# A change to a kernel

A Trainium2 kernel in raw Bass. Each change is traced through the code before it is run; then its result is given, and at the end why.

## The inputs

From the reference program:

~~~python
D_MODEL = 1024
BATCH = 1
SEQ = 2048
DEPTH = 1
N_MIXERS = 2
NORM_EPS = 1e-6
GLA_HEADS = 4
GLA_DK = D_MODEL // 2
GLA_DV = D_MODEL
GLA_DK_HEAD = GLA_DK // GLA_HEADS
GLA_DV_HEAD = GLA_DV // GLA_HEADS
GLA_RANK = 16
GLA_TAU = 16.0
GLA_CHUNK = 64
GLA_IN = 2 * GLA_DK + GLA_DV + GLA_RANK + GLA_DV
DSW_HEADS = 16
DSW_HEAD_DIM = D_MODEL // DSW_HEADS
DSW_WIDTH = DSW_HEADS * DSW_HEAD_DIM
DSW_GROUPS = ((128, 1), (512, 4), (2048, 16))
N_GROUPS = len(DSW_GROUPS)
DSW_IN = N_GROUPS * 3 * DSW_WIDTH + DSW_WIDTH
REL_BUCKETS = 32
REL_MAX_DIST = 2048
CTX_LEN = 256
GRID_W = 64
D_MIX = D_MODEL
D_ATTN = D_MIX // 2
D_CONV = D_MIX - D_ATTN
HEAD_DIM = 64
N_Q_HEADS = D_ATTN // HEAD_DIM
N_KV_HEADS = 2
GROUP = N_Q_HEADS // N_KV_HEADS
ROPE_AXIS_DIM = HEAD_DIM // 2
ROPE_THETA = 10000.0
Q_BLOCK = 128
CONV_WIDTH = 31
CONV_PAD = (CONV_WIDTH - 1) // 2
EPS = 1e-6
Q_LO, Q_HI = 0, D_ATTN
K_LO, K_HI = Q_HI, Q_HI + N_KV_HEADS * HEAD_DIM
D_IN = ZC_HI
def setup_inputs(seed=0):
    out = dict(first_inputs(seed))
    for name, value in second_inputs(seed + 1).items():
        if name != "x":
            out[name + "_2"] = value
    return out
def setup_inputs(seed=0):
    import zlib
    import numpy as np
    out = dict(_drawn_inputs(seed))
    spreads = {}
    factors = {'ctx_2': 8.0,
     'b_mod_2': 4.063,
     'norm_w_2': 3.521,
     'q_norm_w_2': 8.0,
     'k_norm_w_2': 8.0,
     'conv_b_2': 8.0,
     'conv_ln_w_2': 4.416,
     'conv_ln_b_2': 8.0,
     'b_pw_2': 8.0}
    for name, (base, spread) in spreads.items():
        noise = np.random.default_rng([zlib.crc32(name.encode()), seed]).standard_normal(out[name].shape)
        drawn = base * np.exp(spread * noise) if base else spread * noise
        out[name] = __import__('jax').numpy.asarray(drawn.astype(out[name].dtype))
    for name, factor in factors.items():
        out[name] = (out[name] * factor).astype(out[name].dtype)
    return out
~~~

## The kernel

This version passes the check below. Parts that the changes do not touch are left out, as marked.

~~~python
from contextlib import ExitStack
import numpy as np
import concourse.bass as bass
from concourse import mybir
F32 = mybir.dt.float32
F32R = mybir.dt.float32r
U32 = mybir.dt.uint32
ALU = mybir.AluOpType
ACT = mybir.ActivationFunctionType
AX_X = mybir.AxisListType.X
ds = bass.ds
P = 128
SEQ, D = 2048, 1024
KT = D // P
TB = 512
NB = SEQ // TB
NT = TB // P
EPS = 1e-6
UP = 1
# ... lines 20 to 41 left out
def pools(nc, ctx, phase):
    def sb(name, shape, dt=F32):
        return ctx.enter_context(nc.sbuf_tensor(f"{phase}_{name}", shape, dt))
    def ps(name, shape, dt=F32):
        return ctx.enter_context(nc.psum_tensor(f"{phase}_{name}", shape, dt))
    made = []
    starters = (nc.sync, nc.scalar, nc.vector, nc.gpsimd, nc.tensor)
    def sem(name):
        made.append(nc.alloc_semaphore(f"{phase}_{name}"))
        starters[len(made) % len(starters)].sem_inc(made[-1], UP)
        return made[-1]
    ctx.callback(lambda: clear(nc, made))
    return sb, ps, sem
def modulation(nc, d, keep):
    with ExitStack() as ctx:
        sb, ps, sem = pools(nc, ctx, "mod")
# ... lines 58 to 62 left out
        ps_cols = ps("ps_cols", [P, P])
# ... lines 64 to 71 stand in the diff
            sem("cols_made"), sem("cols_copied"), sem("tanh_made"), sem("silu_made"))
# ... lines 73 to 83 stand in the diff
        nc.all_engine_barrier()
        with nc.Block() as block:
            @block.sync
            def _(sp):
                for n in range(NS):
                    if n >= SLOTS:
# ... lines 90 to 106 stand in the diff
                        for half in range(2):
                            act.dma_start(vrows[at:at + 1, 64 * half:64 * half + 64],
                                          d[name].rearrange("(r c) -> r c", r=1)).then_inc(rows_landed, 16)
                    else:
                        act.dma_start(vrows[at:at + n, :], d[name].rearrange("(r c) -> r c", c=P)).then_inc(rows_landed, 16)
# ... lines 112 to 127 stand in the diff
            @block.tensor
            def _(pe):
# ... lines 130 to 133 left out
                for n in range(NS):
# ... lines 135 to 137 left out
                    for k in range(KT):
                        g = k % GROUPS
# ... lines 140 to 145 stand in the diff
                    pe.matmul(ps_mod[:, j:j + 1], rows[:, P * j:P * (j + 1)], group_sum[:, 0:1], start=True, stop=True)
                pe.drain().then_inc(mods_made, 1)
            @block.vector
            def _(dve):
# ... lines 150 to 154 left out
                dve.scalar_tensor_tensor(csil[:], ctan[:], 1.0, cols[:, 0:24], ALU.add, ALU.mult).then_inc(mod_step, 1)
# ... lines 156 to 174 stand in the diff
    dve.scalar_tensor_tensor(t, t, -0.5, y, ALU.mult, ALU.mult).then_inc(step, 1)
    dve.wait_ge(step, UP + n + 2)
    dve.scalar_tensor_tensor(y, t, 1.5, y, ALU.add, ALU.mult).then_inc(step, 2)
SMALL_STEPS = 14
def small_rsqrt(dve, y, v, t, step, n):
    dve.tensor_scalar(t.bitcast(U32), v.bitcast(U32), 1, None, ALU.logical_shift_right).then_inc(step, 1)
    dve.wait_ge(step, UP + n + 1)
    dve.tensor_scalar(y.bitcast(U32), t.bitcast(U32), -1.0, float(0x5f3759df), ALU.mult, ALU.add).then_inc(step, 1)
    for i in range(3):
        dve.wait_ge(step, UP + n + 2 + 4 * i)
        newton_rsqrt(dve, y, v, t, step, n + 2 + 4 * i)
def gla_block(nc, d, keep):
    NPROJ = 24
    NW = NPROJ + KT
    PER = NT
# ... lines 190 to 195 left out
    with ExitStack() as ctx:
        sb, ps, sem = pools(nc, ctx, "gla")
        cols, modv, gains, ident = keep["cols"], keep["modv"], keep["gains"], keep["ident"]
        def col(name):
            at, n = VROWS[name]
# ... lines 201 to 209 stand in the diff
        eb = sb("eb", [P, GLA_H, TB])
        tmp = sb("tmp", [P, 6, TB])
        w_raw = keep["w_raw"]
        w_hi, w_lo = keep["w_hi"][0:3], keep["w_lo"][0:3]
        w2_hi, w2_lo = keep["w_hi"][3], keep["w_lo"][3]
        glr_raw, w_alpha, sel, reset, ones = (keep[n] for n in ("glr_raw", "w_alpha", "sel", "reset", "ones"))
# ... lines 216 to 219 left out
        dec = sb("dec", [P, GLA_H, 2])
# ... lines 221 to 227 stand in the diff
        A = ps("bank_a", [P, TB])
        KV = ps("bank_kv", [P, TB])
# ... lines 230 to 243 stand in the diff
        w2_rounded, w2_rest, w2_kept = sem("w2_rounded"), sem("w2_rest"), sem("w2_kept")
# ... lines 245 to 248 left out
        dif, exps, qs_dve, qs_pool = sem("dif"), sem("exps"), sem("qs_dve"), sem("qs_pool")
        a_done, kd_done, kdt_copied, at_done = sem("a_done"), sem("kd_done"), sem("kdt_copied"), sem("at_done")
        kv, smid, snew, o_done = sem("kv"), sem("smid"), sem("snew"), sem("o_done")
# ... lines 252 to 259 stand in the diff
# ... lines 260 to 262 left out
        u_early, pair_early = keep["u_early"], keep["pair_early"]
# ... lines 264 to 268 left out
        mod_bank, mod_at = T[1], O[:, 0, 0:6 * KT].rearrange("p (j v) -> p j v", v=2)
        slab_landed = [sem(f"slab_landed{i}") for i in range(2)]
        rows_clear, slab_used, row_copied, row_turned, mod_step = (
# ... lines 272 to 278 stand in the diff
            return slice(P * t, P * (t + 1))
        nc.all_engine_barrier()
        with nc.Block() as block:
            @block.sync
            def _(sp):
# ... lines 284 to 333 left out
                for b in range(NB):
                    for j in range(NW):
# ... lines 336 to 343 left out
# ... lines 344 to 357 stand in the diff
# ... lines 358 to 411 left out
            def _(pe):
                def gemm(group, s, banks=G, first_wait=None, between=None):
# ... lines 414 to 419 left out
                    for k in range(KT):
                        if k == BETWEEN_AT and between is not None:
                            between()
                        if first_wait is not None:
                            pe.wait_ge(first_wait[0], UP + first_wait[1] + k + 1)
                        for n, (w, a) in enumerate(((hi, a_hi), (hi, a_lo), (lo, a_hi))):
# ... lines 426 to 440 stand in the diff
                def sum_squares_of_h(b):
                    pe.wait_ge(u_added, UP + (b + 1) * (KT - 1))
                    pe.wait_ge(tv, UP + b + 1)
                    pe.matmul(O[:, 0, :], ones[:], xr[:, 2, :], start=True, stop=True).then_inc(u_sum, 1)
# ... lines 445 to 500 left out
                def transpose_o(b, t):
# ... lines 502 to 504 left out
                    for half in range(2):
# ... lines 506 to 517 stand in the diff
                            last = pe.matmul(T[0][0:RANK, :], w[:, k, :], a[:, k, :], start=(k == 0 and n == 0),
# ... lines 519 to 551 left out
                    for t in range(PER):
                        unit(b, t)
                        for i in range(2):
# ... lines 555 to 559 left out
                            ahead = i == 1 and t + 1 < PER
# ... lines 561 to 564 left out
# ... lines 565 to 583 stand in the diff
                    n = group * 4 + s + 1
                    if n < NW:
# ... lines 586 to 589 left out
                        act.activation(w_hi[n % 3][:], w_raw[n % 2][:], ACT.Copy).then_inc(w_rounded, 1)
                    m = later_tile((n - 1) // NW, (n - 1) % NW)
                    if m is not None:
# ... lines 593 to 616 stand in the diff
                    act.wait_ge(tln, UP + b + 1)
# ... lines 618 to 623 stand in the diff
                def root_of_h(b):
                    act.wait_ge(u_ms, UP + b + 1)
                    act.activation(u_root, u_mean, ACT.Ln).then_inc(u_ln, 1)
# ... lines 627 to 646 left out
                for n in range(2):
# ... lines 648 to 657 stand in the diff
                    act.activation(glr_t[:], T[0][0:RANK, :], ACT.Copy).then_inc(glr_copied, 1)
# ... lines 659 to 665 stand in the diff
# ... lines 666 to 738 left out
                    def square_x1(c):
                        act.wait_ge(x1, UP + b * 8 + c + 1)
                        if c >= 2:
                            act.wait_ge(sq_added, UP + b * (KT - 1) + max(c - 2, 1))
# ... lines 743 to 776 stand in the diff
                    dve.wait_ge(trs0, UP + b + 1)
                    newton_rsqrt(dve, eb[:, 1, :], eb[:, 0, :], eb[:, 2, :], trs_step, b * 4)
# ... lines 779 to 844 left out
                for b in range(0, NB):
# ... lines 846 to 913 left out
                    def add_squares(c):
                        dve.wait_ge(sq, UP + b * 8 + c + 1)
                        if c == 1:
                            dve.wait_ge(exps, UP + (b + 1) * PER * 5)
                        else:
                            dve.wait_ge(sq_added, UP + b * (KT - 1) + c - 1)
# ... lines 920 to 934 stand in the diff
# ... lines 935 to 937 left out
                dve.wait_ge(x1, UP + 8 * NB)
HD, NQH, NKV = 64, 8, 2
KEYS, CTX = SEQ + 256, 256
TAPS, PAD = 31, 15
LAG = 16
# ... lines 943 to 952 left out
        sb, ps, sem = pools(nc, ctx, "proj")
        cols, modv, gains, ident = keep["cols"], keep["modv"], keep["gains"], keep["ident"]
        u_hi, u_lo = [keep["a_hi"], sb("u_hi1", [P, KT, TB], F32R)], [keep["a_lo"], sb("u_lo1", [P, KT, TB], F32R)]
# ... lines 956 to 963 left out
        ones = sb("ones", [P, P])
# ... lines 965 to 976 left out
        G = [ps(f"bank_g{i}", [P, TB]) for i in range(2)]
        BN, BS, BV, BQ = (ps(n, [P, TB]) for n in ("bank_n", "bank_s", "bank_v", "bank_q"))
        consts, cleared, conv_w_turned, conv_w_done = (sem(n) for n in ("consts", "cleared", "conv_w_turned", "conv_w_done"))
# ... lines 980 to 1008 left out
        x_st = sb("x_st", [P, 4, NC])
        BX = ps("bank_x", [P, TB])
        ones_landed = sem("ones_landed")
        x_landed, x_sq, x_ms, x_ln, x_rs0, x_step, x_n, x_t, x_u, x_hi, x_lo = (
            sem(n) for n in ("x_landed", "x_sq", "x_ms", "x_ln", "x_rs0", "x_step", "x_n", "x_t", "x_u", "x_hi", "x_lo"))
# ... lines 1014 to 1472 left out
        sb, ps, sem = pools(nc, ctx, "att")
        ident = keep["ident"]
# ... lines 1475 to 1478 left out
        ones = sb("ones", [P, P])
# ... lines 1480 to 1492 left out
        O = ps("bank_o", [P, TB])
        (v_landed, ones_landed, k_hi_done, k_lo_done, cleared, ones_row) = (
            sem(n) for n in ("v_landed", "ones_landed", "k_hi_done", "k_lo_done", "cleared", "ones_row"))
# ... lines 1496 to 1769 left out
def output(nc, d, keep):
    NC = 4
    TILES = NC + KT
    with ExitStack() as ctx:
        sb, ps, sem = pools(nc, ctx, "out")
        cols, modv, ident = keep["cols"], keep["modv"], keep["ident"]
# ... lines 1776 to 1783 left out
        h1 = sb("h1", [P, KT, TB])
        c_hi, c_lo = sb("c_hi", [P, NC, TB], F32R), sb("c_lo", [P, NC, TB], F32R)
        f_hi, f_lo = sb("f_hi", [P, KT, TB], F32R), sb("f_lo", [P, KT, TB], F32R)
        sq = sb("sq", [P, TB])
# ... lines 1788 to 1799 stand in the diff
        ones_landed, w_hi_done, w_lo_done, lnb_done = (sem(n) for n in ("ones_landed", "w_hi_done", "w_lo_done", "lnb_done"))
        y_landed, at_landed, za_landed, zc_landed, h1_landed = (
            sem(n) for n in ("y_landed", "at_landed", "za_landed", "zc_landed", "h1_landed"))
# ... lines 1803 to 1811 stand in the diff
# ... lines 1812 to 1814 left out
        with nc.Block() as block:
            @block.sync
            def _(sp):
# ... lines 1818 to 1837 left out
                with sp.Fori(0, NB) as b:
# ... lines 1839 to 1842 left out
                    sp.wait_ge(gated, UP + 8 * b + 4)
                    sp.sem_inc(loads_begun, 1)
                    sp.dma_start(at[:], tiles("att")[:, :, ds(nxt * TB, TB)]).then_inc(at_landed, 16)
                    sp.wait_ge(f_lo_done, UP + 8 * b + 8)
# ... lines 1847 to 1860 stand in the diff
            def _(pool):
                for n in range(2, NWT):
                    pool.wait_ge(w_hi_done, UP + n + 1)
                    pool.tensor_tensor(wo_lo[:, n - 2, :], w_raw[n % 4], wo_hi[:, n - 2, :].bitcast(F32), ALU.subtract).then_inc(w_lo_done, 1)
            @block.tensor
            def _(pe):
# ... lines 1867 to 1881 stand in the diff
                    elif n < NC + 2:
                        pe.wait_ge(gated, UP + KT * b + NC + n - 1)
# ... lines 1884 to 1895 left out
                with pe.Fori(0, NB) as b:
                    for j in range(NC):
                        product(b, j, NC, wp_hi, wp_lo, slice(P * j, P * (j + 1)), c_hi, c_lo, c_lo_done)
# ... lines 1899 to 1912 stand in the diff
# ... lines 1913 to 1929 left out
                def round_y(b):
                    if not isinstance(b, int):
                        act.wait_ge(prod, UP + TILES * b - KT)
# ... lines 1933 to 1942 stand in the diff
# ... lines 1943 to 1961 left out
                with act.Fori(0, NB) as b:
                    act.wait_ge(prod, UP + TILES * b)
                    for k in range(KT):
# ... lines 1965 to 1972 stand in the diff
                            rsqrt_y(b + 1)
                        if c == 5:
# ... lines 1975 to 1982 stand in the diff
# ... lines 1983 to 2072 left out
        sb, _, sem = pools(nc, ctx, "mid")
        keep = dict(keep, a_hi=sb("a_hi", [P, KT, TB], F32R), a_lo=sb("a_lo", [P, KT, TB], F32R), x1=sb("x1", [P, KT, TB]),
                    w_hi=[sb(f"w_hi{s}", [P, KT, P], F32R) for s in range(4)],
                    w_lo=[sb(f"w_lo{s}", [P, KT, P], F32R) for s in range(4)],
                    u_early=[sem(f"u_early{h}") for h in range(2)], pair_early=[sem(f"pair_early{s}") for s in range(4)])
        with ExitStack() as first:
            sb, _, sem = pools(nc, first, "first")
            early = dict(keep, xr=sb("xr", [P, 8, TB]), w_raw=[sb(f"w_raw{s}", [P, KT, P]) for s in range(2)],
                         glr_raw=sb("glr_raw", [P, KT, RANK]), w_alpha=sb("w_alpha", [RANK, GLA_H * GLA_DK]), sel=sb("sel", [P, P], U32),
                         reset=sb("reset", [P, TB]), ones=sb("ones", [P, P]), csil=sb("csil", [P, 24]),
                         group_sum=sb("group_sum", [GROUP_ROWS, 2]), consts=sem("consts"),
                         w_landed=[sem(f"w_landed{s}") for s in range(2)])
# ... lines 2085 to 2088 left out
def program(nc, d, phases=PHASES):
    with ExitStack() as ctx:
        keep = {"ident": ctx.enter_context(nc.sbuf_tensor("ident_sb", [P, P], F32)),
                "cols": ctx.enter_context(nc.sbuf_tensor("cols", [P, P], F32)),
                "modv": ctx.enter_context(nc.sbuf_tensor("modv", [P, 3, 24], F32)),
                "gains": ctx.enter_context(nc.sbuf_tensor("gains", [P, 3, 8], F32)),
                "half_gn": ctx.enter_context(nc.sbuf_tensor("half_gn", [P, 2], F32))}
        for phase in phases:
            phase(nc, d, keep)
def shape_constants():
    i = np.arange(P)
    sel = ((i[:, None] <= i[None, :]) & (i[:, None] // CHUNK == i[None, :] // CHUNK)).astype(np.uint32)
    reset = np.broadcast_to((np.arange(TB) % CHUNK != 0).astype(np.float32), (P, TB)).copy()
# ... lines 2102 to 2113 left out
    head_ones = (i[:, None] // HD == i[None, :] // HD).astype(np.float32)
    group_sum = np.zeros((GROUP_ROWS, 2), np.float32)
    for g in range(0, GROUP_ROWS, GROUP_GAP):
# ... lines 2117 to 2123 stand in the diff
def kernel(**inputs):
    import concourse.bacc as bacc
    from concourse.bass_utils import run_bass_kernel_spmd
# ... lines 2127 to 2133 stand in the diff
    for name, a in arrays.items():
        d[name] = nc.dram_tensor(f"in_{name}", a.shape, mybir.dt.from_np(a.dtype), kind="ExternalInput").ap()
# ... lines 2136 to 2142 stand in the diff
~~~

## The check

Each version is built for the chip and then run in the instruction-level simulator with its race detector on. The run must end, and the outputs must be finite and agree with the reference within bounds. A version can fail by a data race, a semaphore race, a deadlock, NaN or inf, wrong values, a read of memory that it has not written, or a refusal by the build. The simulator fills memory that was never written with NaN and refuses most reads of bytes that still belong to an earlier tile.

## Change 1, to the kernel above

~~~diff
--- before.py
+++ after.py
@@ -64,8 +64,10 @@
         rows = sb("rows", [GROUP_ROWS, 3 * D])
         bank = [ps(f"bank{i}", [P, WC]) for i in range(2)]
         ps_mod = ps("ps_mod", [P, 24])
-        unread = ps("unread", [P, D])
-        x_st = sb("x_st", [P, 4, NT])
+        ps_sum = ps("ps_sum", [P, TB])
+        square, root, step_t, total, mean = (sb(n, s) for n, s in (
+            ("square", [P, 2, TB]), ("root", [P, TB]), ("step_t", [P, TB]), ("total", [P, TB]), ("mean", [P, TB])))
+        ones = keep["ones"]
         rows_clear, rows_landed, consts_landed = sem("rows_clear"), sem("rows_landed"), sem("consts_landed")
         parts_clear, group_sum_landed = sem("parts_clear"), sem("group_sum_landed")
         cols_made, cols_copied, tanh_made, silu_made = (
@@ -73,11 +75,11 @@
         slab_landed = [sem(f"slab_landed{s}") for s in range(SLOTS)]
         slab_used, row_copied = sem("slab_used"), sem("row_copied")
         mods_made, mod_step = sem("mods_made"), sem("mod_step")
-        x_landed, x_squared, x_mean, x_step, x_scaled = (
-            sem(n) for n in ("x_landed", "x_squared", "x_mean", "x_step", "x_scaled"))
+        x_landed, ones_landed, x_squared, x_added, x_summed, x_mean, x_ln, x_rs0, x_step, x_scaled = (
+            sem(n) for n in ("x_landed", "ones_landed", "x_squared", "x_added", "x_summed", "x_mean", "x_ln", "x_rs0", "x_step", "x_scaled"))
         cols, modv, gains, ident = keep["cols"], keep["modv"], keep["gains"], keep["ident"]
         csil, group_sum = keep["csil"], keep["group_sum"]
-        x_tok = keep["xr"][:].rearrange("p a b -> p (a b)").rearrange("p (t n) -> p t n", t=NT)
+        xr = keep["xr"]
         def col(name):
             at, n = VROWS[name]
             return cols[:, at:at + n]
@@ -90,17 +92,19 @@
                         sp.wait_ge(slab_used, UP + n - SLOTS + 1)
                     sp.dma_start(wslab[n % SLOTS][:], d["ada_w"].rearrange("(k p) n -> p k n", p=P)[:, :, WC * n:WC * (n + 1)]
                                  ).then_inc(slab_landed[n % SLOTS], 16)
-                sp.dma_start(x_tok, d["x"].rearrange("(t p) n -> p t n", p=P)[:, 0:NT, :]).then_inc(x_landed, 16)
+                    if n == 1:
+                        sp.dma_start(xr[:], d["x_t"].rearrange("(c p) t -> p c t", p=P)[:, :, 0:TB]).then_inc(x_landed, 16)
                 w_in = d["gla_w_in"].rearrange("(k p) n -> p k n", p=P)
                 for n in range(2):
                     sp.dma_start(keep["w_raw"][n][:], w_in[:, :, P * n:P * (n + 1)]).then_inc(keep["w_landed"][n], 16)
                 sp.dma_start(keep["glr_raw"][:], w_in[:, :, GLA_VEND:GLA_VEND + RANK]).then_inc(keep["consts"], 16)
-                for name, src in (("sel", "sel"), ("reset", "reset"), ("ones", "ones"), ("w_alpha", "gla_w_alpha")):
+                for name, src in (("sel", "sel"), ("reset", "reset"), ("w_alpha", "gla_w_alpha")):
                     sp.dma_start(keep[name][:], d[src]).then_inc(keep["consts"], 16)
             @block.scalar
             def _(act):
                 act.dma_start(ident[:], d["ident"]).then_inc(consts_landed, 16)
                 act.dma_start(group_sum[:], d["group_sum"]).then_inc(group_sum_landed, 16)
+                act.dma_start(ones[:], d["ones"]).then_inc(ones_landed, 16)
                 act.wait_ge(rows_clear, UP + 1)
                 for name, (at, n) in VROWS.items():
                     if name in ("q_norm_w_2", "k_norm_w_2"):
@@ -112,16 +116,26 @@
                 act.wait_ge(cols_copied, UP + 1)
                 act.activation(ctan[:], cols[:, 0:24], ACT.Tanh, scale=0.5).then_inc(tanh_made, 1)
                 act.wait_ge(parts_clear, UP + 1)
+                def square_x(chunks):
+                    act.wait_ge(x_landed, UP + 16)
+                    for c in chunks:
+                        if c >= 2:
+                            act.wait_ge(x_added, UP + max(c - 2, 1))
+                        act.activation(square[:, c % 2, :], xr[:, c, :], ACT.Square).then_inc(x_squared, 1)
                 for n in range(NS):
                     act.wait_ge(slab_used, UP + n + 1)
                     for g in range(GROUPS):
                         part = slice(GROUP_GAP * g, GROUP_GAP * g + 1)
                         act.activation(rows[part, WC * n:WC * (n + 1)], bank[n % 2][part, :], ACT.Copy).then_inc(row_copied, 1)
-                act.wait_ge(x_landed, UP + 16)
-                for t in range(NT):
-                    if t:
-                        act.wait_ge(x_squared, UP + t)
-                    act.activation(unread[:], x_tok[:, t, :], ACT.Square, accum_out=x_st[:, 0, t:t + 1]).then_inc(x_squared, 1)
+                    if n == 2:
+                        square_x(range(0, 4))
+                    if n == 3:
+                        square_x(range(4, KT))
+                    if n == 4:
+                        act.wait_ge(x_mean, UP + 1)
+                        act.activation(root[:], mean[:], ACT.Ln).then_inc(x_ln, 1)
+                        act.wait_ge(x_ln, UP + 1)
+                        act.activation(root[:], root[:], ACT.Exp, scale=-0.5).then_inc(x_rs0, 1)
             @block.gpsimd
             def _(pool):
                 pool.memset(rows[:], 0.0).then_inc(parts_clear, 1)
@@ -140,6 +154,10 @@
                         last = pe.matmul(bank[n % 2][GROUP_GAP * g:GROUP_GAP * g + 1, :], csil[:, k:k + 1], wslab[n % SLOTS][:, k, :],
                                          start=(k < GROUPS), stop=(k >= KT - GROUPS))
                     last.then_inc(slab_used, 1)
+                    if n == 4:
+                        pe.wait_ge(ones_landed, UP + 16)
+                        pe.wait_ge(x_added, UP + KT - 1)
+                        pe.matmul(ps_sum[:], ones[:], total[:], start=True, stop=True).then_inc(x_summed, 1)
                 pe.wait_ge(group_sum_landed, UP + 16)
                 pe.wait_ge(row_copied, UP + GROUPS * NS)
                 for j in range(3 * KT):
@@ -156,19 +174,24 @@
                 dve.wait_ge(mod_step, UP + 1)
                 dve.tensor_scalar(csil[:], csil[:], 0.5, None, ALU.mult).then_inc(silu_made, 1)
                 dve.tensor_scalar(keep["half_gn"][:], col("gla_norm_g"), 0.5, None, ALU.mult).then_inc(mod_step, 1)
+                for c in range(1, KT):
+                    dve.wait_ge(x_squared, UP + c + 1)
+                    if c > 1:
+                        dve.wait_ge(x_added, UP + c - 1)
+                    dve.tensor_tensor(total[:], square[:, 0, :] if c == 1 else total[:], square[:, c % 2, :], ALU.add).then_inc(x_added, 1)
+                dve.wait_ge(x_summed, UP + 1)
+                dve.tensor_scalar(mean[:], ps_sum[:], 1.0 / D, EPS, ALU.mult, ALU.add).then_inc(x_mean, 1)
+                dve.wait_ge(x_rs0, UP + 1)
+                newton_rsqrt(dve, root[:], mean[:], step_t[:], x_step, 0)
+                dve.wait_ge(x_step, UP + 4)
                 dve.wait_ge(mods_made, UP + 1)
                 dve.tensor_tensor(modv[:, 0, :], ps_mod[:], col("ada_b"), ALU.add).then_inc(mod_step, 1)
                 dve.wait_ge(mod_step, UP + 3)
                 dve.scalar_tensor_tensor(gains[:, 0, :], modv[:, 0, 8:16], 1.0, col("norm_g"), ALU.add, ALU.mult).then_inc(mod_step, 1)
-                dve.wait_ge(x_squared, UP + NT)
-                dve.tensor_scalar(x_st[:, 1, :], x_st[:, 0, :], 1.0 / D, EPS, ALU.mult, ALU.add).then_inc(x_mean, 1)
-                dve.wait_ge(x_mean, UP + 1)
-                small_rsqrt(dve, x_st[:, 2, :], x_st[:, 1, :], x_st[:, 3, :], x_step, 0)
-                dve.wait_ge(x_step, UP + SMALL_STEPS)
-                for t in range(NT):
-                    dve.tensor_scalar(x_tok[:, t, :], x_tok[:, t, :], x_st[:, 2, t:t + 1], None, ALU.mult).then_inc(x_scaled, 1)
-                dve.wait_ge(x_scaled, UP + NT)
                 dve.wait_ge(mod_step, UP + 4)
+                for c in range(KT):
+                    dve.scalar_tensor_tensor(xr[:, c, :], xr[:, c, :], gains[:, 0, c:c + 1], root[:], ALU.mult, ALU.mult).then_inc(x_scaled, 1)
+                dve.wait_ge(x_scaled, UP + KT)
 def newton_rsqrt(dve, y, v, t, step, n):
     dve.tensor_tensor(t, v, y, ALU.mult).then_inc(step, 1)
     dve.wait_ge(step, UP + n + 1)
@@ -201,9 +224,8 @@
             return cols[:, at:at + n]
         a_hi, a_lo = keep["a_hi"], keep["a_lo"]
         xr = keep["xr"]
-        xtok = xr[:].rearrange("p a b -> p (a b)").rearrange("p (t n) -> p t n", t=NT)
         o_t = keep["x1"]
-        xrc = sb("xrc", [P, 2, NT, P])
+        xrc = sb("xrc", [P, 2, TB])
         qk = sb("qk", [P, 2, GLA_H, TB])
         v_tok = sb("v_tok", [P, NT, D])
         zb = sb("zb", [P, GLA_H, TB])
@@ -221,7 +243,6 @@
         s_in = sb("s_in", [P, 2, GLA_H, GLA_DV])
         s_mid = sb("s_mid", [P, GLA_H, GLA_DV])
         on = sb("on", [P, D])
-        xst = sb("xst", [P, 4, NT])
         ost = sb("ost", [P, 4, GLA_H])
         G = [ps(f"bank_g{i}", [P, TB]) for i in range(2)]
         T = [ps(f"bank_t{i}", [P, TB]) for i in range(2)]
@@ -230,14 +251,12 @@
         O = ps("bank_o", [P, 2, TB])
         def kv_at(h, c):
             return ((KV, T[1]), (A, T[0]))[h // 2][c][:, GLA_DV * (h % 2):GLA_DV * (h % 2 + 1)]
-        XB = (A, KV)
-        def turned_x(c):
-            return qk[:, c // 4, c % 4, :]
         scores_seen = sem("scores_seen")
         consts, glr_split, cleared = keep["consts"], sem("glr_split"), sem("cleared")
-        x_landed, sq_sum, ms, rs_step, xn = (
-            sem(n) for n in ("x_landed", "sq_sum", "ms", "rs_step", "xn"))
-        xt, hf, h_hi, h_lo = sem("xt"), sem("hf"), sem("h_hi"), sem("h_lo")
+        x_sq, x_added, x_summed, x_mean, x_ln, x_rs0, x_step, x_scaled, h_hi, h_lo = (
+            sem(n) for n in ("x_sq", "x_added", "x_summed", "x_mean", "x_ln", "x_rs0", "x_step", "x_scaled", "h_hi", "h_lo"))
+        x_landed = [sem(f"x_landed{i}") for i in range(2)]
+        xr_landed = [sem(f"xr_landed{i}") for i in range(2)]
         w_landed = keep["w_landed"]
         pair_landed = [sem(f"pair_landed{s}") for s in range(3)]
         w_kept = [sem(f"w_kept{s}") for s in range(3)]
@@ -252,8 +271,7 @@
         osq, oms, ors_step, on_done, ot, ot_copied = (
             sem(n) for n in ("osq", "oms", "ors_step", "on_done", "ot", "ot_copied"))
         tanh_r, r_done, y_done, y_hi, y_lo = (sem(n) for n in ("tanh_r", "r_done", "y_done", "y_hi", "y_lo"))
-        xr_landed, xr_t, xr_copied, x1, sq, sq_added, sqs = (
-            sem(n) for n in ("xr_landed", "xr_t", "xr_copied", "x1", "sq", "sq_added", "sqs"))
+        x1, sq, sq_added, sqs = (sem(n) for n in ("x1", "sq", "sq_added", "sqs"))
         tv, tln, trs0, trs_step, h1, h1_stored = (
             sem(n) for n in ("tv", "tln", "trs0", "trs_step", "h1", "h1_stored"))
         u_sq, u_added, u_sum, u_ms, u_ln, u_rs0, u_step, u_scaled, u_hi_made, u_lo_made, u_stored = (
@@ -272,7 +290,7 @@
             sem(n) for n in ("rows_clear", "slab_used", "row_copied", "row_turned", "mod_step"))
         w_in = d["gla_w_in"].rearrange("(k p) n -> p k n", p=P)
         w_out = d["gla_w_out"].rearrange("(k p) n -> p k n", p=P)
-        x = d["x"].rearrange("(t p) n -> p t n", p=P)
+        x_t = d["x_t"].rearrange("(c p) t -> p c t", p=P)
         h1t = d["h1t"].rearrange("(c p) t -> p c t", p=P)
         u_of = {part: d[part].rearrange("(c p) t -> p c t", p=P) for part in ("u_hi", "u_lo")}
         def tok(t):
@@ -344,14 +362,14 @@
                         m = later_tile(b, j - 2)
                         if m is not None:
                             keep_later(m)
-                        c = j - 22
+                        c = j - 23
                         if 0 <= c < KT:
-                            sp.wait_ge(xr_t, UP + b * 8 + c)
-                            sp.dma_start(xrc[:, c % 2, :, :], x[:, NT * b:NT * (b + 1), P * c:P * (c + 1)]).then_inc(xr_landed, 16)
+                            sp.wait_ge(x1, UP + b * 8 + max(c - 1, 0))
+                            sp.dma_start(xrc[:, c % 2, :], x_t[:, c, b * TB:(b + 1) * TB]).then_inc(xr_landed[c % 2], 16)
                             if c in (1, 2) and b + 1 < NB:
-                                half = slice(2 * (c - 1), 2 * c)
+                                half = slice(4 * (c - 1), 4 * c)
                                 sp.wait_ge(y_lo, UP + b * 8 + 4 * c)
-                                sp.dma_start(xtok[:, half, :], x[:, NT * (b + 1) + half.start:NT * (b + 1) + half.stop, :]).then_inc(x_landed, 16)
+                                sp.dma_start(xr[:, half, :], x_t[:, half, (b + 1) * TB:(b + 2) * TB]).then_inc(x_landed[c - 1], 16)
                         if j == 3 and b:
                             store_h1(b - 1)
                         if j == 9 and b:
@@ -426,15 +444,9 @@
                             last = pe.matmul(banks[s % 2][:], w[:, k, :], a[:, k, :], start=(k == 0 and n == 0),
                                              stop=(k == KT - 1 and n == 2))
                     last.then_inc(proj, 1)
-                def transpose_x(b, chunks):
-                    if b:
-                        pe.wait_ge(xn, UP + (b - 1) * 4 + 4)
-                    for c in chunks:
-                        if c >= 2:
-                            pe.wait_ge(hf, UP + b * 8 + c - 1)
-                        for t in range(NT):
-                            last = pe.transpose(XB[c % 2][:, tok(t)], xtok[:, t, P * c:P * (c + 1)], ident[:])
-                        last.then_inc(xt, 1)
+                def sum_squares_of_x(b):
+                    pe.wait_ge(x_added, UP + b * (KT - 1))
+                    pe.matmul(O[:, 1, :], ones[:], eb[:, 2, :], start=True, stop=True).then_inc(x_summed, 1)
                 def sum_squares(b):
                     pe.wait_ge(sq_added, UP + (b + 1) * (KT - 1))
                     pe.matmul(O[:, 0, :], ones[:], eb[:, 3, :], start=True, stop=True).then_inc(sqs, 1)
@@ -506,12 +518,11 @@
                         for c in range(4):
                             last = pe.transpose(T[half][:, tok(c)], on[:, tok(4 * half + c)], ident[:])
                         last.then_inc(ot, 1)
-                pe.wait_ge(consts, UP + 80)
+                pe.wait_ge(consts, UP + 64)
                 pe.wait_ge(cleared, UP + 2)
                 pe.wait_ge(glr_split, UP + 2)
-                transpose_x(0, range(KT))
                 for b in range(0, NB):
-                    pe.wait_ge(xr_copied, UP + b * 8)
+                    pe.wait_ge(ot_copied, UP + b * 8)
                     for k in range(KT):
                         pe.wait_ge(h_lo, UP + b * 8 + k + 1)
                         for n, (w, a) in enumerate(((glr_hi, a_hi), (glr_hi, a_lo), (glr_lo, a_hi))):
@@ -565,19 +576,10 @@
                     pe.wait_ge(ot_copied, UP + b * 8 + 8)
                     for c in range(KT):
                         if c >= 2:
-                            pe.wait_ge(xr_copied, UP + b * 8 + c - 1)
-                        pe.wait_ge(xr_landed, UP + b * 128 + 16 * c + 16)
-                        for t in range(NT):
-                            last = pe.transpose(T[c % 2][:, tok(t)], xrc[:, c % 2, t, :], ident[:])
-                        last.then_inc(xr_t, 1)
-                        if c >= 2:
                             pe.wait_ge(x1, UP + b * 8 + c - 1)
-                        ahead = b + 1 < NB and c >= KT - 2
-                        n = 4 * (c - (KT - 2))
-                        if ahead:
-                            transpose_x(b + 1, (n, n + 1))
+                        ahead = b + 1 < NB and c == 5
                         gemm(b * 8 + 6 + c // 4, c % 4, first_wait=(y_lo, b * 8) if c == 0 else None,
-                             between=(lambda: transpose_x(b + 1, (n + 2, n + 3))) if ahead else None)
+                             between=(lambda: sum_squares_of_x(b + 1)) if ahead else None)
             @block.scalar
             def _(act):
                 def round_next(group, s):
@@ -593,24 +595,22 @@
                         act.wait_ge(w_landed[m % 2], UP + 16 * (NW // 2) + 16 * (m // 2) + 16)
                         act.wait_ge(w2_kept, UP + 32 * m)
                         act.activation(w2_hi[:], w_raw[m % 2][:], ACT.Copy).then_inc(w2_rounded, 1)
-                def squares_of_x(b, landed):
-                    act.wait_ge(x_landed, UP + landed)
-                    for t in range(NT):
-                        if t:
-                            act.wait_ge(sq_sum, UP + (b - 1) * 4 + t)
-                        act.activation(O[:].rearrange("p a b -> p (a b)"), xtok[:, t, :], ACT.Square,
-                                       accum_out=xst[:, 0, t:t + 1]).then_inc(sq_sum, 1)
-                def shift_x(b, chunks):
-                    act.wait_ge(qs_dve, UP + b * 8)
-                    act.wait_ge(qs_pool, UP + b * 8)
-                    for c in chunks:
-                        act.wait_ge(xt, UP + b * 8 + c + 1)
-                        act.activation(turned_x(c), XB[c % 2][:], ACT.Identity, bias=modv[:, 0, c:c + 1],
-                                       scale=gains[:, 0, c:c + 1]).then_inc(hf, 1)
+                def squares_of_x(b, half):
+                    act.wait_ge(x_landed[half], UP + 16 * b)
+                    for c in range(4 * half, 4 * half + 4):
+                        if c >= 2:
+                            act.wait_ge(x_added, UP + (b - 1) * (KT - 1) + max(c - 2, 1))
+                        act.activation(tmp[:, 2 + c % 2, :], xr[:, c, :], ACT.Square).then_inc(x_sq, 1)
+                def root_of_x(b):
+                    act.wait_ge(x_mean, UP + b)
+                    act.activation(eb[:, 1, :], eb[:, 0, :], ACT.Ln).then_inc(x_ln, 1)
+                    act.wait_ge(x_ln, UP + b)
+                    act.activation(eb[:, 1, :], eb[:, 1, :], ACT.Exp, scale=-0.5).then_inc(x_rs0, 1)
                 def round_h(b, c):
-                    act.wait_ge(hf, UP + b * 8 + c + 1)
+                    if b:
+                        act.wait_ge(x_scaled, UP + (b - 1) * 8 + c + 1)
                     act.wait_ge(proj, UP + b * NW)
-                    act.activation(a_hi[:, c, :], turned_x(c), ACT.Copy).then_inc(h_hi, 1)
+                    act.activation(a_hi[:, c, :], xr[:, c, :], ACT.Identity, bias=modv[:, 0, c:c + 1]).then_inc(h_hi, 1)
                 def rsqrt_x1(b):
                     act.wait_ge(tv, UP + b + 1)
                     act.activation(eb[:, 1, :], eb[:, 0, :], ACT.Ln).then_inc(tln, 1)
@@ -618,6 +618,7 @@
                     act.activation(eb[:, 1, :], eb[:, 1, :], ACT.Exp, scale=-0.5).then_inc(trs0, 1)
                 def square_h1(b, c):
                     act.wait_ge(h1, UP + b * 8 + c + 1)
+                    act.wait_ge(h_lo, UP + (b + 2) * 8)
                     if c >= 2:
                         act.wait_ge(u_added, UP + b * (KT - 1) + max(c - 2, 1))
                     act.activation(xr[:, c % 2, :], o_t[:, c, :], ACT.Square).then_inc(u_sq, 1)
@@ -648,10 +649,9 @@
                     load_slab(n)
                 act.wait_ge(w_landed[0], UP + 16)
                 act.activation(w_hi[0][:], w_raw[0][:], ACT.Copy).then_inc(w_rounded, 1)
-                act.wait_ge(consts, UP + 80)
+                act.wait_ge(consts, UP + 64)
                 act.activation(glr_hi[:], glr_raw[:], ACT.Copy).then_inc(proj_out, 1)
                 for c in range(KT):
-                    shift_x(0, (c,))
                     round_h(0, c)
                 for b in range(0, NB):
                     act.wait_ge(glr_done, UP + b + 1)
@@ -659,7 +659,6 @@
                     for j in range(8):
                         round_next(b * 8 + j // 4, j % 4)
                         act.wait_ge(proj, UP + b * NW + j + 1)
-                        act.wait_ge(h_lo, UP + b * 8 + j + 1)
                         act.activation(qk[:, j // 4, j % 4, :], G[j % 2][:], ACT.Copy,
                                        scale=float(GLA_DK) ** -0.5 if j < 4 else 1.0).then_inc(proj_out, 1)
                         if b == 0 and 1 <= j < NS - 1:
@@ -743,34 +742,41 @@
                         act.activation(tmp[:, c % 2, :], o_t[:, c, :], ACT.Square).then_inc(sq, 1)
                     for c in range(KT):
                         round_next(b * 8 + 6 + c // 4, c % 4)
-                        act.wait_ge(xr_t, UP + b * 8 + c + 1)
-                        if c >= 2:
-                            act.wait_ge(x1, UP + b * 8 + c - 1)
-                        act.activation(tmp[:, 2 + c % 2, :], T[c % 2][:], ACT.Copy).then_inc(xr_copied, 1)
                         if c and b + 1 < NB:
                             square_x1(c - 1)
-                        if c == 3 and b + 1 < NB:
-                            squares_of_x(b + 1, b * 32 + 32)
-                        if c >= KT - 2 and b + 1 < NB:
-                            shift_x(b + 1, range(4 * (c - (KT - 2)), 4 * (c - (KT - 2)) + 4))
+                        if c in (3, 4) and b + 1 < NB:
+                            squares_of_x(b + 1, c - 3)
+                        if c == 5 and b + 1 < NB:
+                            root_of_x(b + 1)
                     if b + 1 < NB:
                         for c in range(KT):
                             round_h(b + 1, c)
                         square_x1(KT - 1)
             @block.vector
             def _(dve):
-                def norm_x(b):
-                    dve.wait_ge(sq_sum, UP + (b - 1) * 4 + 4)
-                    dve.tensor_scalar(xst[:, 1, :], xst[:, 0, :], 1.0 / D, EPS, ALU.mult, ALU.add).then_inc(ms, 1)
-                    dve.wait_ge(ms, UP + b)
-                    small_rsqrt(dve, xst[:, 2, :], xst[:, 1, :], xst[:, 3, :], rs_step, (b - 1) * SMALL_STEPS)
-                    dve.wait_ge(rs_step, UP + b * SMALL_STEPS)
-                    for t in range(NT):
-                        dve.tensor_scalar(xtok[:, t, :], xtok[:, t, :], xst[:, 2, t:t + 1], None, ALU.mult).then_inc(xn, 1)
+                def add_squares_of_x(b, chunks):
+                    for c in chunks:
+                        dve.wait_ge(x_sq, UP + (b - 1) * 8 + c + 1)
+                        if c == 1:
+                            dve.wait_ge(exps, UP + b * PER * 5)
+                        else:
+                            dve.wait_ge(x_added, UP + (b - 1) * (KT - 1) + c - 1)
+                        dve.tensor_tensor(eb[:, 2, :], tmp[:, 2, :] if c == 1 else eb[:, 2, :], tmp[:, 2 + c % 2, :], ALU.add).then_inc(x_added, 1)
+                def mean_of_x(b):
+                    dve.wait_ge(x_summed, UP + b)
+                    dve.tensor_scalar(eb[:, 0, :], O[:, 1, :], 1.0 / D, EPS, ALU.mult, ALU.add).then_inc(x_mean, 1)
+                def newton_of_x(b):
+                    dve.wait_ge(x_rs0, UP + b)
+                    newton_rsqrt(dve, eb[:, 1, :], eb[:, 0, :], eb[:, 2, :], x_step, (b - 1) * 4)
+                    dve.wait_ge(x_step, UP + b * 4)
+                def scale_x(b, chunks):
+                    for c in chunks:
+                        dve.scalar_tensor_tensor(xr[:, c, :], xr[:, c, :], gains[:, 0, c:c + 1], eb[:, 1, :], ALU.mult, ALU.mult).then_inc(x_scaled, 1)
                 def split_h(b):
                     for c in range(KT):
                         dve.wait_ge(h_hi, UP + b * 8 + c + 1)
-                        dve.tensor_tensor(a_lo[:, c, :], turned_x(c), a_hi[:, c, :].bitcast(F32), ALU.subtract).then_inc(h_lo, 1)
+                        dve.scalar_tensor_tensor(a_lo[:, c, :], xr[:, c, :], modv[:, 0, c:c + 1], a_hi[:, c, :].bitcast(F32),
+                                                 ALU.add, ALU.subtract).then_inc(h_lo, 1)
                 def norm_x1(b):
                     dve.wait_ge(sqs, UP + b + 1)
                     dve.tensor_scalar(eb[:, 0, :], O[:, 0, :], 1.0 / D, EPS, ALU.mult, ALU.add).then_inc(tv, 1)
@@ -920,15 +926,24 @@
                         dve.tensor_tensor(eb[:, 3, :], tmp[:, 0, :] if c == 1 else eb[:, 3, :], tmp[:, c % 2, :], ALU.add).then_inc(sq_added, 1)
                     def add_x(c):
                         dve.wait_ge(proj, UP + b * NW + NPROJ + c + 1)
-                        dve.wait_ge(xr_copied, UP + b * 8 + c + 1)
-                        dve.scalar_tensor_tensor(o_t[:, c, :], G[c % 2][:], modv[:, 0, 16 + c:17 + c], tmp[:, 2 + c % 2, :],
+                        dve.wait_ge(xr_landed[c % 2], UP + b * 64 + 16 * (c // 2) + 16)
+                        dve.scalar_tensor_tensor(o_t[:, c, :], G[c % 2][:], modv[:, 0, 16 + c:17 + c], xrc[:, c % 2, :],
                                                  ALU.mult, ALU.add).then_inc(x1, 1)
                     for c in range(KT - 1):
                         add_x(c)
                         if c >= 2 and b + 1 < NB:
                             add_squares(c - 1)
-                        if c == 4 and b + 1 < NB:
-                            norm_x(b + 1)
+                        if b + 1 < NB:
+                            if c == 3:
+                                add_squares_of_x(b + 1, range(1, 4))
+                            if c == 4:
+                                add_squares_of_x(b + 1, range(4, KT))
+                                mean_of_x(b + 1)
+                            if c == 5:
+                                newton_of_x(b + 1)
+                                scale_x(b + 1, range(0, 4))
+                            if c == 6:
+                                scale_x(b + 1, range(4, KT))
                     if b + 1 < NB:
                         split_h(b + 1)
                     add_x(KT - 1)
@@ -1788,12 +1803,10 @@
         acc = sb("acc", [P, TB])
         th = sb("th", [P, TB])
         rs = sb("rs", [P, TB])
-        ob = sb("ob", [P, 2, NT, P])
         ones = sb("ones", [P, P])
         half_lnb = sb("half_lnb", [P, NC])
         w_raw = [h1[:].rearrange("p a b -> p (a b)")[:, D * i:D * (i + 1)] for i in range(4)]
         G = [ps(f"bank_g{i}", [P, TB]) for i in range(2)]
-        T = [ps(f"bank_t{i}", [P, TB]) for i in range(2)]
         BM, BV = ps("bank_m", [P, TB]), ps("bank_v", [P, TB])
         w_landed = [sem(f"w_landed{i}") for i in range(4)]
         loads_begun = sem("loads_begun")
@@ -1803,9 +1816,8 @@
         biased, mean_sum, centred, squared, var_sum, var_done, ln_done, rs0_done, rs_step, normed, tanh_done, shifted, swished, c_hi_done, c_lo_done = (
             sem(n) for n in ("biased", "mean_sum", "centred", "squared", "var_sum", "var_done", "ln_done", "rs0_done", "rs_step",
                              "normed", "tanh_done", "shifted", "swished", "c_hi_done", "c_lo_done"))
-        prod, gated, f_hi_done, f_lo_done, x_out, turned, t_read = (
-            sem(n) for n in ("prod", "gated", "f_hi_done", "f_lo_done", "x_out", "turned", "t_read"))
-        stored = [sem(f"stored{i}") for i in range(2)]
+        prod, gated, f_hi_done, f_lo_done, x_out, stored = (
+            sem(n) for n in ("prod", "gated", "f_hi_done", "f_lo_done", "x_out", "stored"))
         wp_lo_done, gate_halved, y_added, sq_added = (sem(n) for n in ("wp_lo_done", "gate_halved", "y_added", "sq_added"))
         half_gate = sb("half_gate", [P, KT])
         NWT = KT + 2
@@ -1847,14 +1859,14 @@
                     sp.sem_inc(loads_begun, 1)
                     sp.dma_start(z[:, 0:NC, :], tiles("za")[:, :, ds(nxt * TB, TB)]).then_inc(za_landed, 16)
                     sp.dma_start(z[:, NC:KT, :], tiles("zc")[:, :, ds(nxt * TB, TB)]).then_inc(zc_landed, 16)
-                    out = d["out"].rearrange("(t p) n -> p t n", p=P)
                     for c in range(KT):
-                        sp.wait_ge(t_read, UP + 8 * b + c + 1)
+                        sp.wait_ge(x_out, UP + 8 * b + c + 1)
                         sp.sem_inc(loads_begun, 1)
-                        sp.dma_start(out[:, ds(b * NT, NT), P * c:P * (c + 1)], ob[:, c % 2, :, :]).then_inc(stored[c % 2], 16)
+                        sp.dma_start(d["out"][P * c:P * (c + 1), ds(b * TB, TB)], h1[:, c, :]).then_inc(stored, 16)
+                    sp.wait_ge(stored, UP + 16 * KT * b + 16 * KT)
+                    sp.sem_inc(loads_begun, 1)
                     sp.dma_start(h1[:], tiles("h1t")[:, :, ds(nxt * TB, TB)]).then_inc(h1_landed, 16)
-                for i in range(2):
-                    sp.wait_ge(stored[i], UP + 16 * 4 * NB)
+                sp.wait_ge(stored, UP + 16 * KT * NB)
                 for s in (y_landed, at_landed, za_landed, zc_landed, h1_landed):
                     sp.wait_ge(s, UP + 16 * (NB + 1))
             @block.gpsimd
@@ -1867,15 +1879,6 @@
                 def sums(b, bank, ready, src, done):
                     pe.wait_ge(ready, UP + (b + 1) * (NC - 1))
                     pe.matmul(bank[:], ones[:], src, start=True, stop=True).then_inc(done, 1)
-                def turn_back(b, c):
-                    pe.wait_ge(x_out, UP + 8 * b + c + 1)
-                    if c >= 2:
-                        pe.wait_ge(t_read, UP + 8 * b + c - 1)
-                    else:
-                        pe.wait_ge(t_read, UP + 8 * b)
-                    for t in range(NT):
-                        last = pe.transpose(T[c % 2][:, P * t:P * (t + 1)], h1[:, c, P * t:P * (t + 1)], ident[:])
-                    last.then_inc(turned, 1)
                 def product(b, n, kts, w_hi, w_lo, cols_of, a_hi, a_lo, ready):
                     if n < 2:
                         pe.wait_ge(x_out, UP + KT * b)
@@ -1899,14 +1902,10 @@
                     pe.wait_ge(w_lo_done, UP + KT)
                     for c in range(KT):
                         product(b, NC + c, KT, wo_hi, wo_lo, slice(P * c, P * (c + 1)), f_hi, f_lo, f_lo_done)
-                        if c >= 2:
-                            turn_back(b, c - 2)
                         if c == 0:
                             sums(b + 1, BM, y_added, acc[:], mean_sum)
                         if c == 2:
                             sums(b + 1, BV, sq_added, acc[:], var_sum)
-                    turn_back(b, KT - 2)
-                    turn_back(b, KT - 1)
             @block.scalar
             def _(act):
                 def square_y(b):
@@ -1933,10 +1932,6 @@
                     for k in range(NC):
                         act.wait_ge(swished, UP + 4 * b + k + 1)
                         act.activation(c_hi[:, k, :], y[:, k, :], ACT.Copy).then_inc(c_hi_done, 1)
-                def read_turned(b, c):
-                    act.wait_ge(turned, UP + 8 * b + c + 1)
-                    act.wait_ge(stored[c % 2], UP + 64 * b + 16 * (c // 2))
-                    act.activation(ob[:, c % 2, :, :], T[c % 2][:].rearrange("p (t i) -> p t i", t=NT), ACT.Copy).then_inc(t_read, 1)
                 at0 = VROWS["conv_ln_b_2"][0]
                 act.activation(half_lnb[:], cols[:, at0:at0 + NC], ACT.Copy, scale=0.5).then_inc(lnb_done, 1)
                 act.wait_ge(lnb_done, UP + 1)
@@ -1965,8 +1960,6 @@
                         act.wait_ge(gated, UP + 8 * b + k + 1)
                         act.activation(f_hi[:, k, :], z[:, k, :], ACT.Copy).then_inc(f_hi_done, 1)
                     for c in range(KT):
-                        if c >= 2:
-                            read_turned(b, c - 2)
                         if c == 1:
                             square_y(b + 1)
                         if c == 3:
@@ -1975,8 +1968,6 @@
                             tanh_y(b + 1)
                         if c == 6:
                             round_y(b + 1)
-                    read_turned(b, KT - 2)
-                    read_turned(b, KT - 1)
             @block.vector
             def _(dve):
                 def bias_y(b):
@@ -2117,7 +2108,7 @@
         group_sum[g, 0] = group_sum[g + 1, 1] = 1.0
     return {"ident": np.eye(P, dtype=np.float32), "group_sum": group_sum, "sel": sel, "reset": reset, "ones": np.ones((P, P), np.float32),
             "head_ones": head_ones, "head_sum": head_sum, "head_spread": head_spread, "cos": np.cos(angle), "sin": np.sin(angle) * sign[:, None]}
-_INS = ["x", "ctx_2", "c", "c_2", "c_ctx_2", "ada_w", "ada_b", "norm_g", "gla_w_in", "gla_w_alpha", "gla_b_alpha", "gla_norm_g",
+_INS = ["x_t", "ctx_2", "c", "c_2", "c_ctx_2", "ada_w", "ada_b", "norm_g", "gla_w_in", "gla_w_alpha", "gla_b_alpha", "gla_norm_g",
         "gla_w_out", "final_g", "w_mod_2", "b_mod_2", "norm_w_2", "w_in_2", "q_norm_w_2", "k_norm_w_2", "conv_w_2", "conv_b_2",
         "conv_ln_w_2", "conv_ln_b_2", "w_pw_2", "b_pw_2", "w_out_2"]
 _LEADING_ONE = [n for n in _INS if n not in ("final_g", "c_ctx_2")]
@@ -2127,7 +2118,8 @@
     nc = bacc.Bacc("TRN2", target_bir_lowering=False, num_devices=1)
     arrays, d = {}, {}
     for name in _INS:
-        a = np.ascontiguousarray(inputs[name])
+        a = np.asarray(inputs["x"]).swapaxes(1, 2) if name == "x_t" else inputs[name]
+        a = np.ascontiguousarray(a)
         arrays[name] = a[0] if name in _LEADING_ONE else a
     arrays.update(shape_constants())
     feeds = {}
@@ -2136,7 +2128,7 @@
         feeds[f"in_{name}"] = a
     for name, shape in SCRATCH.items():
         d[name] = nc.dram_tensor(f"scratch_{name}", shape, F32).ap()
-    d["out"] = nc.dram_tensor("out_0", (SEQ, D), F32, kind="ExternalOutput").ap()
+    d["out"] = nc.dram_tensor("out_0", (D, SEQ), F32, kind="ExternalOutput").ap()
     program(nc, d)
     result = run_bass_kernel_spmd(nc, [feeds], core_ids=[0])
-    return np.asarray(result.results[0]["out_0"]).reshape(1, SEQ, D)
+    return np.ascontiguousarray(np.asarray(result.results[0]["out_0"]).reshape(D, SEQ).T).reshape(1, SEQ, D)
~~~

### Trace

1. Hunks, in order.
- `modulation` buffers: `unread`, `x_st` go; PSUM `ps_sum`, SBUF `square`, `root`, `step_t`, `total`, `mean` and new semaphores come.
- sync and scalar queues: channel-major x goes to `xr` at n == 1; `ones` moves from `consts` to `ones_landed`.
- scalar, tensor, vector in `modulation`: squares at n 2 and 3, a ones matmul at n 4, Ln/Exp root, Newton, scaling of `xr`.
- `gla_block` names: `xrc` is [P,2,TB]; `xst`, `XB`, `turned_x`, `xr_t`, `xr_copied` go; `x_landed`, `xr_landed` become pairs.
- sync: c = j - 23, new waits. Tensor: transposes go, `sum_squares_of_x` comes, the `T[0]` guard is `ot_copied`. Scalar: squares, root, `round_h`, a new wait in `square_h1`. Vector: adds, mean, Newton, scale, `split_h`, `add_x`.
- `output`: turning removed, stores from `h1`, one `stored`. Host: `x_t`, output (D, SEQ).

2. `modulation` storage. Additions are 4 + 2 + 2 + 2 + 2 = 12 KiB per partition, less 64 bytes for `x_st`. `SLOTS` and `wslab` are left out, so no total can be formed. PSUM falls by one bank (`unread` took two, `ps_sum` takes one).

3. Can the first sum stall? Scalar at n=2 squares chunks 0..3; chunk 2 waits `x_added` 1, which vector makes after `x_squared` 2. At n=3 chunk 7 waits 5, made after square 6. Tensor at n=4 waits `UP + KT - 1`, that is for all 7 adds, all made from work at n ≤ 3. Scalar at n=4 waits `x_mean`, which needs only `x_summed`. No cycle. `square[:, c % 2]` is reused only after its add: chunk 2 after add 1, chunk 7 after add 5.

4. Is every new operand written first? `ones` is awaited by `ones_landed` 16, `total` by seven adds, `root` by `x_rs0` and then `x_step` 4 (Newton adds 1+1+2). `gains[:, 0]` is awaited through `mod_step` 4. The last wait is `x_scaled` 8, before the next phase. `ps_sum` is written by tensor and read by vector, which is legal.

5. `consts`: glr_raw, sel, reset, w_alpha give 64, and both printed waits became 64. Other waits on it, if any, stand in lines left out; nothing printed still asks for 80.

6. Block 0 of `gla_block`. `round_h(0, c)` skips `x_scaled`, since `modulation` already scaled; it writes a_hi = round(xr + shift). `split_h` computes (xr + shift) - a_hi. The old value was x·r·gain + shift, and the new `xr` is x·gain·r. The arithmetic agrees.

7. `xrc` slots. Chunk c waits `x1 >= b*8 + max(c-1,0)`. For c=2 that is b*8+1, so chunk 0 has been read; for c=7 it is 6, so chunk 5 has been read; c=0 and c=1 wait for all of the previous block. Each semaphore gets 4·16 = 64 per block, matching `b*64 + 16*(c//2) + 16`. DMA c+2 starts only after chunk c landed and was consumed, so no two DMAs in flight share one semaphore. The Trainium skill on DMA says only the full count proves landing, and full counts are what is awaited.

8. `xr` reload. The former halves were tokens 0,1 and 2,3, flat elements 0..2047 and 2048..4095 per partition. These are chunks 0..3 and 4..7, the same bytes as slice(0,4) and slice(4,8), under the same `y_lo` waits of 4 and 8. `x_landed[half]` reaches 16·b for block b.

9. Does `sp` starve the others? Weight tile 24+c+1 is wanted by scalar at its trip c.
- Scalar trip 4 wants tile 29, loaded at the latest behind the wait of j=28: c=5, x1 ≥ 4, that is `add_x(3)`. Before it vector needs only `add_squares(1)`.
- Scalar trip 5 wants tile 30, loaded at the latest behind the wait of j=29: x1 ≥ 5, `add_x(4)`. Before it come x adds 1..3, whose squares came at scalar trip 3.
- Scalar trip 6 wants tile 31, loaded at the latest behind the wait of j=30: x1 ≥ 6, `add_x(5)`. Before it comes `mean_of_x`, which waits for the matmul inside gemm 5. That matmul waits for x adds 4..7, fed by scalar trip 4. Tile 29 is already there.
No cycle.

10. Scalar against vector inside trips 3 to 7. Trip 3: squares 2,3 wait add 1; vector reaches it after `add_x(3)` and `add_squares(2)`, whose square (`square_x1(2)`) precedes in the same scalar trip. Trip 5: `square_x1(4)` waits two `sq_added`, made at vector trip 3; then `root_of_x` waits the mean. Vector trip 5 needs square 4, issued before the root. Trip 7: `square_x1(6)` needs `add_x(6)`, ahead of `split_h`. `round_h` then waits all 32 products; gemm 7 waits x1 of chunk 5 only, and `add_x(7)` comes after `split_h`. It closes.

11. Shared scratch. `tmp[:, 2..3]` now hold squares; scalar has already passed an x1 wait, which lies behind this block's attention through y and the product. `eb[:, 2]` is first written after `exps` b·20 and after products that depend on the attention results. Newton overwrites it only after `x_summed`. `eb[:, 1]` is read by `scale_x`; `split_h` waits on `h_hi`, behind `x_scaled` 8, before vector can come to the next block's `norm_x1`. `O[:, 1, :]` is a different 2 KiB bank from `O[:, 0, :]`. Its mean is read before `x_scaled`, hence before the `h_lo` that tensor awaits for the next block.

12. Does anything overwrite `xr` while h still lives there? Formerly h stood in `qk`. `square_h1(b, c)` writes `xr[:, c % 2, :]` and now waits `h_lo` (b+2)·8, the whole split of block b+1. If called for b = 3 it would want 40 with only 32 made. The printed `store_h1(b - 1)` under `if ... and b` and the squares of x1 under `b + 1 < NB` both show that h1 is handled only for b ≤ 2 here: 32 is enough. The call site is left out. Gate writers of `xr` stand behind projections that need `h_lo`.

13. `qk` lost the `qs_dve`, `qs_pool` and `h_lo` waits. The remaining write waits for `proj` of b·NW + j + 1. That product lies after all of block b-1 on tensor, which consumed the qs results. `h_lo` no longer concerns `qk`. The `T[0]` guard `ot_copied` b·8 covers its last reader, since x no longer goes through T.

14. `output`. Each store waits `x_out` 8b + c + 1. The eight share `stored`, but the wait is for the full 128(b+1), so no partial mixture meets it. The `h1` reload follows it, so the next trip's data cannot overtake the stores. The last trip ends at 512, the awaited total. Was `turn_back` guarding anything else? Its waits protected only its own read of `h1` and its write of `T`; products keep their own `x_out` and `gated` waits. Vector cannot get the next `h1` before the reload.

15. Host: `swapaxes(1, 2)` then `a[0]` gives (1024, 2048); `_LEADING_ONE` is built from `_INS` and contains `x_t`. The result is reshaped to (D, SEQ) and transposed. The layout agrees.

16. No fault follows from the printed lines. The riskiest new access is the square of h1 into `xr` rows 0 and 1 while h is held there; `act.wait_ge(h_lo, UP + (b + 2) * 8)` closes it. What remains is the unseen space of `modulation` and unseen waits on `consts`. The forecast is a pass.

Verdict before the run: it passes the check (chance of passing: 80 in 100).

### Result

The version passed the check.

## Why change 1 passed

A near version deadlocked:

~~~text
DeadlockException: Deadlock detected!
simulate(): machine quiescent with 32 timeline(s) still parked — deadlock:
  core 0 I-1180: parked on SemWait { wait: SyncWait { sync_type: semaphore, id: 135, ant_name: Some("gla_w_rounded"), wait_mode: sem_ge_imm, wait_value: Some(3), wait_reg: None }, receive_overhead_ns: 35 }
  core 0 I-1386: parked on SemWait { wait: SyncWait { sync_type: semaphore, id: 106, ant_name: Some("first_consts"), wait_mode: sem_ge_imm, wait_value: Some(81), wait_reg: None }, receive_overhead_ns: 12 }
[cut]
~~~

From that version to this one:

~~~diff
--- before.py
+++ after.py
@@ -519,5 +519,5 @@
                             last = pe.transpose(T[half][:, tok(c)], on[:, tok(4 * half + c)], ident[:])
                         last.then_inc(ot, 1)
-                pe.wait_ge(consts, UP + 80)
+                pe.wait_ge(consts, UP + 64)
                 pe.wait_ge(cleared, UP + 2)
                 pe.wait_ge(glr_split, UP + 2)
@@ -650,5 +650,5 @@
                 act.wait_ge(w_landed[0], UP + 16)
                 act.activation(w_hi[0][:], w_raw[0][:], ACT.Copy).then_inc(w_rounded, 1)
-                act.wait_ge(consts, UP + 80)
+                act.wait_ge(consts, UP + 64)
                 act.activation(glr_hi[:], glr_raw[:], ACT.Copy).then_inc(proj_out, 1)
                 for c in range(KT):
~~~

The change moves the load of `ones` off `keep["consts"]`: it leaves the sync loop and now reports to `ones_landed`. The semaphore used to collect five DMAs (`glr_raw`, `sel`, `reset`, `ones`, `w_alpha`), 5·16 = 80. Now four remain, 4·16 = 64. Both printed waits, on tensor and on scalar in `gla_block`, became `UP + 64`, that is 65 with UP = 1, exactly the start value plus four completions. The bytes of `ones` are covered elsewhere: tensor waits `ones_landed` before the first ones matmul, and `modulation` is over before `gla_block` begins.

The near version kept `UP + 80` in both places. Its message shows a wait for 81 on `first_consts`, which can only reach 65, so it parks for ever. The other printed park, `gla_w_rounded` at 3, is likely a follower: scalar rounds tile 0, giving 2, then stops at `consts` and never makes the second rounding. Which engine each instruction id belongs to is not printed.

The deciding rule comes from the code: a wait may ask for no more than the increments that remain. That a DMA completion adds 16 is in the code and in the Trainium skill on DMA. A chip run of the near version is not run, but by the same count the waits could not be met there.

The trace in hindsight. The forecast was right. Step 5 decided it: four loads give 64 and "both printed waits became 64". The pass settles step 2's open space total in `modulation` and step 5's doubt about unseen waits on `consts`, as far as the simulator goes. Step 12 rested on left-out lines for the call site of `square_h1` and for the gate writers of `xr`; step 9 rested on the left-out place of the weight load inside the sync loop. Step 16 named the `h_lo` wait as the riskiest point; what removing that wait would do is not run.

To carry over. When a change takes one DMA off a semaphore shared by several loads, recount the increments that remain and compare them with every wait on that semaphore, on each engine and in later phases, and check that the moved load has its own wait before its first reader.
